# Opening of the kernel: finer interleaving of the prompt transposes, the first weight split and the first value-projection products

A Trainium2 kernel in Tile, reviewed for correctness before it was run.

## The reference

~~~python
import math
import jax, jax.numpy as jnp
from jax import lax
import numpy as np
D_MODEL = 2048
BATCH = 1
SEQ = 512
DEPTH = 1
DEC_BATCH = 8
DEC_SEQ = 4
PAST_LEN = 4096
PAGE_SIZE = 128
M_HEADS = 4
M_WIDTH = D_MODEL
M_HEAD_DIM = M_WIDTH // M_HEADS
M_CHUNK = 64
A_HEADS = 32
A_HEAD_DIM = 64
A_KV_HEADS = 4
A_GROUP = A_HEADS // A_KV_HEADS
A_WIDTH = A_HEADS * A_HEAD_DIM
A_KV_WIDTH = A_KV_HEADS * A_HEAD_DIM
WINDOW = 128
DN_ALPHA = (2.0 * DEPTH) ** 0.25
DN_BETA = (8.0 * DEPTH) ** -0.25
LN_EPS = 1e-5
SPLITS = (M_WIDTH, M_WIDTH, M_WIDTH, M_WIDTH, M_WIDTH,
          A_WIDTH, A_KV_WIDTH, A_KV_WIDTH, A_WIDTH,
          D_MODEL, D_MODEL,
          M_HEADS, M_HEADS)
SPLIT_SCALES = (1.0, 1.0, DN_BETA, 1.0, 1.0,
                1.0, 1.0, DN_BETA, 1.0,
                1.0, 1.0,
                1.0, 1.0)
IN_COLS = sum(SPLITS)
kernel_name = 'hybrid_mlstm_swa_decode_step'
def _layernorm(x, w, b):
    xf = x.astype(jnp.float32)
    mu = jnp.mean(xf, axis=-1, keepdims=True)
    var = jnp.mean(jnp.square(xf - mu), axis=-1, keepdims=True)
    return (xf - mu) * lax.rsqrt(var + LN_EPS) * w.astype(jnp.float32) + b.astype(jnp.float32)
def _alibi_slopes():
    return 2.0 ** (-8.0 * jnp.arange(1, A_HEADS + 1, dtype=jnp.float32) / A_HEADS)
def _in_proj(x, w_in, b_igate, b_fgate):
    B, T, _ = x.shape
    u = jnp.einsum('btd,dc->btc', x, w_in)
    parts = []
    start = 0
    for width in SPLITS:
        parts.append(u[..., start:start + width])
        start += width
    q_m, k_m, v_m, o_m, z_m, q_a, k_a, v_a, z_a, g_m, g_a, i_pre, f_pre = parts
    mh = lambda a: a.reshape(B, T, M_HEADS, M_HEAD_DIM)
    ig = (i_pre + b_igate).astype(jnp.float32)
    lf = jax.nn.log_sigmoid((f_pre + b_fgate).astype(jnp.float32))
    return (mh(q_m), mh(k_m), mh(v_m), o_m, z_m,
            q_a.reshape(B, T, A_KV_HEADS, A_GROUP, A_HEAD_DIM),
            k_a.reshape(B, T, A_KV_HEADS, A_HEAD_DIM),
            v_a.reshape(B, T, A_KV_HEADS, A_HEAD_DIM),
            z_a, g_m, g_a, ig, lf)
def _mlstm_chunk(carry, inp):
    C, n, m = carry
    q, k, v, ig, lf = inp
    L = q.shape[2]
    b = jnp.cumsum(lf, axis=-1)
    causal = jnp.tril(jnp.ones((L, L), dtype=bool))
    log_d = jnp.where(causal, b[..., :, None] - b[..., None, :] + ig[..., None, :], -jnp.inf)
    log_inter = b + m[..., None]
    m_row = jnp.maximum(jnp.max(log_d, axis=-1), log_inter)
    d = jnp.exp(log_d - m_row[..., None])
    inter = jnp.exp(log_inter - m_row)
    s = jnp.einsum('bhtd,bhsd->bhts', q, k) * d
    num = jnp.einsum('bhts,bhsd->bhtd', s, v) + inter[..., None] * jnp.einsum('bhtk,bhkv->bhtv', q, C)
    den = jnp.sum(s, axis=-1) + inter * jnp.einsum('bhtk,bhk->bht', q, n)
    h = num / jnp.maximum(jnp.abs(den), jnp.exp(-m_row))[..., None]
    b_last = b[..., -1]
    log_w = b_last[..., None] - b + ig
    m_new = jnp.maximum(b_last + m, jnp.max(log_w, axis=-1))
    w = jnp.exp(log_w - m_new[..., None])
    decay = jnp.exp(b_last + m - m_new)
    C_new = decay[..., None, None] * C + jnp.einsum('bhsk,bhsv->bhkv', w[..., None] * k, v)
    n_new = decay[..., None] * n + jnp.einsum('bhs,bhsk->bhk', w, k)
    return (C_new, n_new, m_new), h
def _mlstm(q, k, v, ig, lf, C0, n0, m0):
    B, T = q.shape[:2]
    L = math.gcd(M_CHUNK, T)
    nc = T // L
    def to_chunks(a):
        a = a.astype(jnp.float32).reshape((B, nc, L) + a.shape[2:])
        return jnp.moveaxis(jnp.moveaxis(a, 1, 0), 3, 2)
    qc = to_chunks(q) * (M_HEAD_DIM ** -0.5)
    carry0 = (C0.astype(jnp.float32), n0.astype(jnp.float32), m0.astype(jnp.float32))
    (C, n, m), h = lax.scan(_mlstm_chunk, carry0,
                            (qc, to_chunks(k), to_chunks(v), to_chunks(ig), to_chunks(lf)))
    h = jnp.swapaxes(jnp.moveaxis(h, 0, 1), 2, 3).reshape(B, T, M_HEADS, M_HEAD_DIM)
    return h, C, n, m
def _sink_attend(q, k, v, dist, valid, slopes, sinks):
    s = jnp.einsum('...qhgd,...khd->...hgqk', q, k).astype(jnp.float32) * (A_HEAD_DIM ** -0.5)
    s = s - slopes.reshape(A_KV_HEADS, A_GROUP)[:, :, None, None] * dist[..., None, None, :, :].astype(jnp.float32)
    s = jnp.where(valid[..., None, None, :, :], s, -jnp.inf)
    sink = jnp.broadcast_to(sinks.astype(jnp.float32).reshape(A_KV_HEADS, A_GROUP)[:, :, None, None],
                            s.shape[:-1] + (1,))
    p = jax.nn.softmax(jnp.concatenate([s, sink], axis=-1), axis=-1)[..., :-1]
    return jnp.einsum('...hgqk,...khd->...qhgd', p.astype(v.dtype), v)
def _swa_prompt(q, k, v, slopes, sinks):
    B, S = q.shape[:2]
    nb = S // WINDOW
    qb = q.reshape(B, nb, WINDOW, A_KV_HEADS, A_GROUP, A_HEAD_DIM)
    kb = k.reshape(B, nb, WINDOW, A_KV_HEADS, A_HEAD_DIM)
    vb = v.reshape(B, nb, WINDOW, A_KV_HEADS, A_HEAD_DIM)
    pad = ((0, 0), (1, 0), (0, 0), (0, 0), (0, 0))
    kk = jnp.concatenate([jnp.pad(kb, pad)[:, :-1], kb], axis=2)
    vv = jnp.concatenate([jnp.pad(vb, pad)[:, :-1], vb], axis=2)
    qi = jnp.arange(WINDOW)[:, None]
    kj = jnp.arange(2 * WINDOW)[None, :]
    dist = qi + WINDOW - kj
    blk = jnp.arange(nb)[:, None, None]
    valid = (dist >= 0) & (dist < WINDOW) & ((blk > 0) | (kj >= WINDOW))
    out = _sink_attend(qb, kk, vv, dist, valid, slopes, sinks)
    return out.reshape(B, S, A_WIDTH)
def _swa_sample(q, k_new, v_new, k_buf, v_buf, slopes, sinks):
    B, T = q.shape[:2]
    Wb = k_buf.shape[1]
    k_all = jnp.concatenate([k_buf.astype(k_new.dtype), k_new], axis=1)
    v_all = jnp.concatenate([v_buf.astype(v_new.dtype), v_new], axis=1)
    qi = jnp.arange(T)[:, None]
    kj = jnp.arange(Wb + T)[None, :]
    dist = Wb + qi - kj
    valid = (dist >= 0) & (dist < WINDOW)
    out = _sink_attend(q, k_all, v_all, dist, valid, slopes, sinks)
    return out.reshape(B, T, A_WIDTH), k_all[:, T:], v_all[:, T:]
def _merge(x, h_m, o_m, z_m, h_a, z_a, g_m, g_a, mlstm_norm_w, w_proj_m, w_proj_a, w_out, ln_w, ln_b):
    B, T, _ = x.shape
    mu = jnp.mean(h_m, axis=-1, keepdims=True)
    var = jnp.mean(jnp.square(h_m - mu), axis=-1, keepdims=True)
    hn = (h_m - mu) * lax.rsqrt(var + LN_EPS) * mlstm_norm_w.astype(jnp.float32).reshape(M_HEADS, M_HEAD_DIM)
    br_m = hn.reshape(B, T, M_WIDTH) * jax.nn.sigmoid(o_m) * jax.nn.silu(z_m)
    br_a = h_a * jax.nn.silu(z_a)
    y = (jax.nn.sigmoid(g_m) * jnp.einsum('btc,cd->btd', br_m, w_proj_m)
         + jax.nn.sigmoid(g_a) * jnp.einsum('btc,cd->btd', br_a, w_proj_a))
    out = jnp.einsum('btc,cd->btd', y, w_out)
    return _layernorm(DN_ALPHA * x + out, ln_w, ln_b).astype(x.dtype)
def setup_inputs(seed: int = 0) -> dict:
    key = jax.random.key(seed)
    ks = jax.random.split(key, 18)
    f32 = jnp.float32
    wb = min(WINDOW, PAST_LEN)
    col_scale = jnp.concatenate([jnp.full((w,), s, f32) for w, s in zip(SPLITS, SPLIT_SCALES)])
    return {
        'x_prompt': jax.random.normal(ks[0], (BATCH, SEQ, D_MODEL), f32),
        'x_sample': jax.random.normal(ks[1], (DEC_BATCH, DEC_SEQ, D_MODEL), f32),
        'state_mlstm_C': jax.random.normal(ks[2], (DEC_BATCH, M_HEADS, M_HEAD_DIM, M_HEAD_DIM), f32),
        'state_mlstm_n': jax.random.normal(ks[3], (DEC_BATCH, M_HEADS, M_HEAD_DIM), f32),
        'state_mlstm_m': 0.5 * jax.random.normal(ks[4], (DEC_BATCH, M_HEADS), f32),
        'state_attn_k': jax.random.normal(ks[5], (DEC_BATCH, wb, A_KV_HEADS, A_HEAD_DIM), f32),
        'state_attn_v': 0.6 * jax.random.normal(ks[6], (DEC_BATCH, wb, A_KV_HEADS, A_HEAD_DIM), f32),
        'w_in': jax.random.normal(ks[7], (D_MODEL, IN_COLS), f32) * (D_MODEL ** -0.5) * col_scale,
        'b_igate': 0.1 * jax.random.normal(ks[8], (M_HEADS,), f32),
        'b_fgate': jnp.linspace(3.0, 6.0, M_HEADS, dtype=f32) + 0.1 * jax.random.normal(ks[9], (M_HEADS,), f32),
        'mlstm_norm_w': 1.0 + 0.1 * jax.random.normal(ks[10], (M_WIDTH,), f32),
        'attn_sinks': 0.5 * jax.random.normal(ks[11], (A_HEADS,), f32),
        'w_proj_m': jax.random.normal(ks[12], (M_WIDTH, D_MODEL), f32) * (M_WIDTH ** -0.5) * DN_BETA,
        'w_proj_a': jax.random.normal(ks[13], (A_WIDTH, D_MODEL), f32) * (A_WIDTH ** -0.5) * DN_BETA,
        'w_out': jax.random.normal(ks[14], (D_MODEL, D_MODEL), f32) * (D_MODEL ** -0.5) * DN_BETA,
        'ln_w': 1.0 + 0.1 * jax.random.normal(ks[15], (D_MODEL,), f32),
        'ln_b': 0.1 * jax.random.normal(ks[16], (D_MODEL,), f32),
    }
def reference(x_prompt, x_sample, state_mlstm_C, state_mlstm_n, state_mlstm_m, state_attn_k, state_attn_v,
              w_in, b_igate, b_fgate, mlstm_norm_w, attn_sinks, w_proj_m, w_proj_a, w_out, ln_w, ln_b):
    slopes = _alibi_slopes()
    y_p = x_prompt
    for _ in range(DEPTH):
        (q_m, k_m, v_m, o_m, z_m, q_a, k_a, v_a, z_a, g_m, g_a, ig, lf) = _in_proj(y_p, w_in, b_igate, b_fgate)
        Bp, Sp = y_p.shape[:2]
        C0 = jnp.zeros((Bp, M_HEADS, M_HEAD_DIM, M_HEAD_DIM), jnp.float32)
        n0 = jnp.zeros((Bp, M_HEADS, M_HEAD_DIM), jnp.float32)
        m0 = jnp.zeros((Bp, M_HEADS), jnp.float32)
        h_m, C_p, n_p, m_p = _mlstm(q_m, k_m, v_m, ig, lf, C0, n0, m0)
        h_a = _swa_prompt(q_a, k_a, v_a, slopes, attn_sinks)
        buf = min(WINDOW, Sp)
        k_buf_p = k_a[:, Sp - buf:]
        v_buf_p = v_a[:, Sp - buf:]
        y_p = _merge(y_p, h_m, o_m, z_m, h_a, z_a, g_m, g_a, mlstm_norm_w, w_proj_m, w_proj_a, w_out, ln_w, ln_b)
    y_s = x_sample
    for _ in range(DEPTH):
        (q_m, k_m, v_m, o_m, z_m, q_a, k_a, v_a, z_a, g_m, g_a, ig, lf) = _in_proj(y_s, w_in, b_igate, b_fgate)
        h_m, C_s, n_s, m_s = _mlstm(q_m, k_m, v_m, ig, lf, state_mlstm_C, state_mlstm_n, state_mlstm_m)
        h_a, k_buf_s, v_buf_s = _swa_sample(q_a, k_a, v_a, state_attn_k, state_attn_v, slopes, attn_sinks)
        y_s = _merge(y_s, h_m, o_m, z_m, h_a, z_a, g_m, g_a, mlstm_norm_w, w_proj_m, w_proj_a, w_out, ln_w, ln_b)
    return (y_p, y_s, C_p, n_p, m_p, k_buf_p, v_buf_p, C_s, n_s, m_s, k_buf_s, v_buf_s)
_drawn_inputs = setup_inputs
def setup_inputs(seed=0):
    import zlib
    import numpy as np
    out = dict(_drawn_inputs(seed))
    spreads = {}
    factors = {'mlstm_norm_w': 8.0, 'attn_sinks': 8.0, 'w_proj_a': 3.275}
    for name, (base, spread) in spreads.items():
        noise = np.random.default_rng([zlib.crc32(name.encode()), seed]).standard_normal(out[name].shape)
        drawn = base * np.exp(spread * noise) if base else spread * noise
        out[name] = __import__('jax').numpy.asarray(drawn.astype(out[name].dtype))
    for name, factor in factors.items():
        out[name] = (out[name] * factor).astype(out[name].dtype)
    return out
~~~

## The kernel before

This version passed the check below.

Parts that the change does not touch are left out, as marked.

~~~python
from contextlib import ExitStack
import numpy as np
import concourse.bass as bass
from concourse import mybir
F32 = mybir.dt.float32
F32R = mybir.dt.float32r
AF = mybir.ActivationFunctionType
ALU = mybir.AluOpType
D = 2048
SEQ = 512
NB = 8
NTS = 4
NS = NB * NTS
T = SEQ + NS
KT = D // 128
MH = 4
MD = 512
AH = 32
KVH = 4
GRP = 8
HD = 64
QM, KM, VM, OM, ZM, QA, KA, VA_, ZA, GM, GA, GI = (
    0, 2048, 4096, 6144, 8192, 10240, 12288, 12544, 12800, 14848, 16896, 18944)
ALPHA = float(np.float32(2.0 ** 0.25))
EPS = 1e-5
NEG = -1.0e30
MSCALE = float(np.float32(MD ** -0.5))
SLOPES = [float(np.float32(2.0 ** (-8.0 * (h + 1) / AH))) for h in range(AH)]
# ... lines 29 to 50 left out
def build(tc, nc, i, o, dbg=None):
    es = ExitStack()
    with es:
        _build(tc, nc, i, o, es)
def _build(tc, nc, i, o, es):
    PSUM = bass.MemoryType.PSUM
    ALL = slice(0, 128)
    def pool(stack, name, bufs, space=None, side=None):
# ... lines 59 to 62 left out
        return stack.enter_context(tc.tile_pool(name=name, bufs=bufs, **kw))
    y_p, y_s, C_p, n_p, m_p, kb_p, vb_p, C_s, n_s, m_s, kb_s, vb_s = o
    V, A, G, PE = nc.vector, nc.scalar, nc.gpsimd, nc.tensor
    cst = pool(es, "cst", 1, side="left")
    act = pool(es, "act", 8, side="left")
    wr = pool(es, "wr", 3)
    wp = pool(es, "wp", 2)
    evp = pool(es, "ev", 3)
    psB = pool(es, "psB", 4, PSUM)
# ... lines 72 to 77 left out
    def sm():
        return psB.tile([128, 512], F32, tag="sm", name=nm("sm"))
    def ev(n=T):
        return evp.tile([128, n], F32, tag="ev", name=nm("ev"))
    def r32(ap):
        return ap.bitcast(F32)
    def two(ap):
# ... lines 85 to 91 left out
    def tick():
        with ExitStack() as place:
            if state.get("end"):
                place.enter_context(tc.issue_after(state["end"].ins))
# ... lines 96 to 101 left out
    cc = cst.tile([128, C_DIST], F32, name="cc")
    sel = cst.tile([128, 32], F32R, name="sel")
    row_h = cst.tile([68, 4], F32R, name="row_h")
    nc.sync.dma_start(cc[:, C_ID:C_ID + 128], i["consts"][:, C_ID:C_ID + 128])
    ident = cc[:, C_ID:C_ID + 128]
    wn = cst.tile([128, 16], F32, name="wn")
    bi = cst.tile([4, 2], F32, name="bi")
    m0t = cst.tile([4, NB], F32, name="m0t")
    m0 = m0t[:]
    sinkb = cst.tile([128, AH], F32, name="sinkb")
    nsinkb = cst.tile([128, AH], F32, name="nsinkb")
    sinkc = cst.tile([128, 1], F32, name="sinkc")
    mh = cst.tile([128, 8], F32, name="mh")
    ones_r = cst.tile([128, 2], F32R, name="ones_r")
    colT1 = cst.tile([128, 5, 4, 4], F32, name="colT1")
    colT2 = cst.tile([128, 5, 3, 4], F32, name="colT2")
    nM = cst.tile([68, T], F32R, name="nM")
    dcb = cst.tile([128, MH, NB], F32, name="dcb")
    dcc = cst.tile([8, MH], F32, name="dcc")
    m8r = cst.tile([128, 8], F32R, name="m8r")
    d_brm = dr.tile([16, 128, T], F32, name="d_brm")
    d_bra = dr.tile([16, 128, T], F32, name="d_bra")
    d_qa = dr.tile([128, 2, GRP, NS], F32, name="d_qa")
    d_ka = dr.tile([2, 128, T], F32, name="d_ka")
    d_vr = dr.tile([T, 256], F32, name="d_vr")
    d_ks = dr.tile([NS, 256], F32, name="d_ks")
    d_q = dr.tile([16, 128, T], F32, name="d_q")
    d_k = dr.tile([16, 128, T], F32, name="d_k")
    d_v = dr.tile([16, 128, T], F32, name="d_v")
    d_g = dr.tile([16, 128, T], F32, name="d_g")
    d_sgm = dr.tile([16, 128, T], F32, name="d_sgm")
    d_sga = dr.tile([16, 128, T], F32, name="d_sga")
    d_t = dr.tile([16, 128, T], F32, name="d_t")
    d_y = dr.tile([16, 128, T], F32, name="d_y")
    d_o = dr.tile([12, 128, T], F32, name="d_o")
    d_kv = dr.tile([MH, 2, 4, 32, 512], F32, name="d_kv")
    def kview(name):
        return i[name].rearrange("(kt p) c -> p kt c", p=128)
    win = kview("w_in")
    def load_part(raw, wv, c0, half, ks_=slice(0, 8)):
        state["load"] = nc.sync.dma_start(raw[:, ks_], wv[:, half * 8 + ks_.start:half * 8 + ks_.stop, c0:c0 + 128])
    def load_half(wv, c0, half):
        raw = wr.tile([128, 8, 128], F32, tag="raw", name=nm("raw"))
        load_part(raw, wv, c0, half)
        return raw
    def split(raw, p=None, tags=("wh", "wl"), parts=1, behind=None):
        p = p or wp
        wh = p.tile([128, 8, 128], F32R, tag=tags[0], name=nm("wh"))
        wl = p.tile([128, 8, 128], F32R, tag=tags[1], name=nm("wl"))
        n = 8 // parts
        for k in range(0, 8, n):
            with tc.issue_after(behind[k // n].ins) if behind else ExitStack():
                state["cast"] = A.copy(wh[:, k:k + n], raw[:, k:k + n])
            state["split"] = V.tensor_tensor(out=wl[:, k:k + n], in0=raw[:, k:k + n], in1=r32(wh[:, k:k + n]),
                                             op=ALU.subtract)
        return wh, wl
    def products(ps, half, wh, wl, xh, xl, cols, every=8, ks=slice(0, 8)):
        for kk in range(ks.start, ks.stop):
            k = half * 8 + kk
            for n, (a, b) in enumerate(((wh, xh), (wh, xl), (wl, xh))):
                for f, c, w in cols:
                    state["product"] = PE.matmul(ps[f][:, :w], a[:, kk], b(k, c, w),
                                                 start=(k == 0 and n == 0), stop=(k == 15 and n == 2))
            if (k + 1) % every == 0:
                tick()
    EVEN = ((0, 0, 272), (1, 272, 272))
    def bank():
        return psA.tile([128, 512], F32, tag="bank", name=nm("bank"))
    def mm():
        return [bank(), bank()]
    def gemm(wv, c0, xh, xl, cols=EVEN, raws=(None, None), every=8, prio=0, before=None, ps=None, halves_=(0, 1)):
        ps = ps or mm()
        for half in halves_:
            if before:
                before(half)
            raw = raws[half] or load_half(wv, c0, half)
            with tc.high_priority(offset=prio) if prio else ExitStack():
                wh, wl = split(raw)
            products(ps, half, wh, wl, xh, xl, cols, every)
        return ps
    def halves(ps, ap, r=ALL):
        return [(ps[f][r, :HT], ap[:, f * HT:f * HT + HT]) for f in range(2)]
    def hilo(src, hi, lo, eng=None):
        state["x_cast"] = A.copy(hi, src)
        (eng or V).tensor_tensor(out=lo, in0=src, in1=r32(hi), op=ALU.subtract)
    def act_tiles(p, s):
        return [p.tile([128, 4, T], F32R, tag="act", name=nm(s)) for _ in range(4)]
    def whole(tiles):
        return lambda k, c, w: tiles[k // 4][:, k % 4, c:c + w]
    HT = T // 2
    def quad(p, s):
        return [p.tile([128, 8, HT], F32R, tag="act", name=nm(s + n)) for n in "hl"]
    a11, a21 = quad(act, "a11"), quad(act, "a21")
    xk2 = [[act.tile([128, 4, T], F32R, tag="act", name=nm("xk2")) for _ in range(2)] for _ in range(2)]
    def xview(p):
        def of(k, c, w):
            if k < 8:
                return (a11, a21)[c // HT][p][:, k, c % HT:c % HT + w]
            return xk2[p][k // 4 - 2][:, k % 4, c:c + w]
        return of
    xh, xl = xview(0), xview(1)
    esX = ExitStack()
    act2 = pool(esX, "act2", 6, side="left")
    S = {}
    esQ = ExitStack()
    wr2 = pool(esQ, "wr2", 3)
    pe_ = pool(esQ, "pe", 1)
    esG = ExitStack()
    tx = pool(esG, "tx", 1)
    esXr = ExitStack()
    xr = pool(esXr, "xr", 2)
    n2r = tx.tile([128, 8, HT], F32, name="n2r")[:]
    s1r, n3r = (act2.tile([128, 8, HT], F32, tag="act", name=nm("r"))[:] for _ in range(2))
    def two_k(ch):
        return slice(ch * 2, ch * 2 + 2)
    xs_src = i["x_sample"].rearrange("b t d -> (b t) d")
    xp_src = i["x_prompt"][0].rearrange("(t p) d -> p t d", p=128)
    warm = sm()
    for _ in range(20):
        PE.transpose(warm[:, 0:128], ident, ident)
    raw0, xt = [], []
    xs = wr2.tile([128, 8, 128], F32, tag="raw2", name=nm("xs"))
    for q in range(4):
        nc.scalar.dma_start(xs[q * 32:q * 32 + 32, 0:4].rearrange("p a b -> p (a b)"), xs_src[:, q * 512:q * 512 + 512])
    for c0, n in ((0, 256), (256, 256), (512, 512), (1024, 512), (1536, 512)):
        if c0 < 1536:
            t_ = xr.tile([128, 4, n], F32, tag=f"x{n}", name=nm("xr"))[:]
        else:
            t_ = act2.tile([128, 8, HT], F32, tag="act", name=nm("xr"))[:].rearrange("p a b -> p (a b)")
            t_ = blk(t_[:, 0:4 * n])
        xdma = nc.sync.dma_start(t_, xp_src[:, :, c0:c0 + n])
        xt += [t_[:, :, c:c + 128] for c in range(0, n, 128)]
        if c0 == 0:
            raw0.append(wr.tile([128, 8, 128], F32, tag="raw", name=nm("raw")))
            load_part(raw0[0], win, VA_, 0, slice(0, 4))
        elif c0 == 256:
            load_part(raw0[0], win, VA_, 0, slice(4, 8))
        elif c0 == 1024:
            raw0.append(load_half(win, VA_, 1))
    state["load"] = xdma
    graw = blk(xs[:, 4], 2)
    with tc.issue_after(xdma.ins):
        for half in range(2):
            nc.sync.dma_start(graw[:, half].rearrange("p (k c) -> p k c", c=8), win[:, half * 8:half * 8 + 8, GI:GI + 8])
        raw0.append(load_half(win, VA_ + 128, 0))
    gate_w = [wr2.tile([128, 8, 128], F32R, tag="raw2", name=nm("wg")) for _ in range(2)]
    for t_ in gate_w:
        G.memset(r32(t_[:]), 0.0)
    pxs = bank()
    def x_group(g, behind=None):
        for q in range(2):
            k = g * 2 + q
            pt = sm()
            for t in range(4):
                with tc.issue_after(behind.ins) if behind and q == 0 else ExitStack():
                    PE.transpose(pt[:, t * 128:t * 128 + 128], xt[k][:, t], ident)
            if k == 2:
                for c in range(4):
                    PE.transpose(pxs[:, c * 128:c * 128 + 128], xs[:, c], ident)
            if k < 8:
                hilo(pt[:, 0:HT], a11[0][:, k], a11[1][:, k])
                hilo(pt[:, HT:SEQ], a21[0][:, k, 0:SEQ - HT], a21[1][:, k, 0:SEQ - HT])
                if k in (1, 3):
                    state["k", k] = state["x_cast"]
            else:
                hilo(pt[:], xk2[0][k // 4 - 2][:, k % 4, 0:SEQ], xk2[1][k // 4 - 2][:, k % 4, 0:SEQ])
                c = (slice(None), k - 8, slice(0, SEQ - HT))
                state["x_end"] = V.tensor_tensor(out=s1r[c], in0=pt[:, HT:SEQ], in1=s1r[c], op=ALU.subtract)
        if g % 2:
            k4 = slice((g // 2) * 4, (g // 2) * 4 + 4)
            src = pxs[:].rearrange("p (c q t) -> p q c t", c=4, q=4)[:, g // 2]
            if g < 4:
                hilo(src, *(a21[p][:, k4, SEQ - HT:HT] for p in range(2)))
                for ch in (g - 1, g):
                    ks_ = two_k(ch)
                    for r_, (h_, l_) in ((n2r, a11), (s1r, a21)):
                        G.tensor_tensor(out=r_[:, ks_], in0=r32(h_[:, ks_]), in1=r32(l_[:, ks_]), op=ALU.add)
                    G.tensor_tensor(out=n3r[:, ks_], in0=n2r[:, ks_], in1=s1r[:, ks_], op=ALU.add)
            else:
                hilo(src, *(xk2[p][g // 2 - 2][:, :, SEQ:T] for p in range(2)))
                c = (slice(None), slice(k4.start - 8, k4.stop - 8), slice(SEQ - HT, HT))
                V.tensor_tensor(out=s1r[c], in0=src, in1=s1r[c], op=ALU.subtract)
    ps0 = mm()
    for g in range(2):
        x_group(g)
    w0 = split(raw0[0], parts=2, behind=(state["k", 1], state["k", 3]))
    products(ps0, 0, *w0, xh, xl, EVEN, ks=slice(0, 4))
    for g in range(2, 4):
        x_group(g, state["product"] if g == 2 else None)
    products(ps0, 0, *w0, xh, xl, EVEN, ks=slice(4, 8))
    for g in range(4, 8):
        x_group(g)
    x_cast = state["x_cast"]
    esXr.close()
    t544 = pool(esG, "t544", 13)
    def t5(dt=F32, n=T):
        return t544.tile([128, n], dt, tag="t544", name=nm("t"))
    G.memset(mh[:], -0.5)
    V.tensor_scalar(ones_r[:], cc[:, 0:2], 0.0, 0.5, op0=ALU.mult, op1=ALU.add)
    for t_ in (row_h, nM):
        G.memset(r32(t_[:]), 0.0)
    for q in (0, 32, 64):
        A.copy(row_h[q:q + 4], cc[q:q + 4, C_ID + q:C_ID + q + 4])
    V.memset(r32(m8r[:]), 0.0)
    def small_loads():
        with tc.issue_after(state["load"].ins):
            nc.sync.dma_start(bi[:, 0:1], i["b_igate"].unsqueeze(1))
            nc.sync.dma_start(bi[:, 1:2], i["b_fgate"].unsqueeze(1))
            nc.sync.dma_start(m0, i["state_mlstm_m"].rearrange("b h -> h b"))
            nc.sync.dma_start(cc[:, 128:C_DIST], i["consts"][:, 128:C_DIST])
        for _ in range(3):
            yield
        with tc.issue_after(state["load"].ins):
            nc.sync.dma_start(wn[:], i["mlstm_norm_w"].rearrange("(a p) -> p a", p=128))
            nc.sync.dma_start(sinkb[:], i["attn_sinks"].partition_broadcast(128))
            nc.sync.dma_start(sinkc[:], i["attn_sinks"].unsqueeze(1).to_broadcast([AH, NTS]))
        for _ in range(3):
            yield
        with tc.issue_after(state["cast"].ins):
            A.copy(sel[:], cc[:, C_SEL:C_SEL + 32])
            for q in (0, 2):
                A.copy(m8r[q * 32:q * 32 + 32], cc[q * 32:q * 32 + 32, C_M8:C_M8 + 8])
    def gates_half(ps, half):
        raw = graw[:, half].rearrange("p (k c) -> p k c", c=8)
        wa, wb = gate_w
        for g in range(2):
            src = raw[:, :, g * 4:g * 4 + 4]
            hi = wa[:, :, g * 32:g * 32 + 4]
            with tc.issue_after(x_cast.ins):
                A.copy(hi, src)
                A.copy(wb[:, :, g * 32:g * 32 + 4], src)
            V.tensor_tensor(out=wa[:, :, 64 + g * 32:68 + g * 32], in0=src, in1=r32(hi), op=ALU.subtract)
        for kk in range(8):
            k = half * 8 + kk
            for n, (a, b) in enumerate(((wa, xh), (wb, xl))):
                for f, c, w in EVEN:
                    PE.matmul(ps[f][:, :w], a[:, kk], b(k, c, w),
                              start=(k == 0 and n == 0), stop=(k == 15 and n == 1))
    def gates(ps):
        def row(n=T):
# ... lines 342 to 348 left out
        for p_, (u_, v_), (ig_, fg_) in zip(ps, *(
                [(a[:, c:c + HT], b[:, c:c + HT]) for c in (0, HT)] for a, b in ((u, u2), (ig, fg)))):
            A.copy(u_, p_[64:68, :HT])
            A.copy(v_, p_[96:100, :HT])
            V.scalar_tensor_tensor(ig_, p_[0:4, :HT], bi[:, 0:1], u_, op0=ALU.add, op1=ALU.add)
            V.scalar_tensor_tensor(fg_, p_[32:36, :HT], 0.0, v_, op0=ALU.add, op1=ALU.add)
# ... lines 355 to 361 left out
        yield
        with tc.issue_after(state["cast"].ins):
            A.activation(e7, f7, AF.Abs)
        A.activation(e7, e7, AF.Exp, scale=-1.0)
        yield
        with tc.issue_after(state["split"].ins):
            V.tensor_scalar(d7, e7, 2.0, None, op0=ALU.add)
        V.reciprocal(d7, d7)
# ... lines 370 to 381 left out
        for _ in range(3):
            yield
        with tc.issue_after(state["split"].ins):
            V.tensor_tensor_scan(c, rst, lf, 0.0, ALU.mult, ALU.add)
        ap = lf
        V.tensor_tensor(out=ap, in0=ig, in1=c, op=ALU.subtract)
        yield
        V.tensor_copy(d0[:, 128:SEQ:128], c[:, 127:SEQ - 1:128])
# ... lines 390 to 431 left out
        yield
        A.copy(nM[0:4], M)
        for q in (32, 64):
            V.tensor_tensor(out=M, in0=M, in1=r32(nM[q - 32:q - 28]), op=ALU.subtract)
            A.copy(nM[q:q + 4], M)
            yield
        reps = []
# ... lines 439 to 460 left out
    def attn_values(kk, vt):
# ... lines 462 to 468 left out
        vr, vs = ev(512), t5(n=128)
        A.copy(vr[:], pt[:])
        V.tensor_copy(vs[:32], pt2[:32, 0:128])
        nc.sync.dma_start(d_vr[0:SEQ, cs].rearrange("(b p) c -> p b c", p=128), blk(vr[:]))
# ... lines 473 to 486 left out
    def x_sums():
        for ch in range(4):
            ks_ = two_k(ch)
            G.tensor_tensor(out=n2r[:, ks_], in0=n2r[:, ks_], in1=s1r[:, ks_], op=ALU.subtract)
            if ch % 2:
                yield
        for name, r_ in (("s1", s1r), ("n3", n3r), ("n2", n2r)):
            h_, l_ = S[name] = quad(act2, name)
            for ch in range(4):
                ks_ = two_k(ch)
                with tc.issue_after(state["x_end"].ins):
                    if name == "n3":
                        A.activation(h_[:, ks_], r_[:, ks_], AF.Copy, scale=-1.0)
                        V.scalar_tensor_tensor(l_[:, ks_], r_[:, ks_], -1.0, r32(h_[:, ks_]), op0=ALU.mult,
                                               op1=ALU.subtract)
                    else:
                        hilo(r_[:, ks_], h_[:, ks_], l_[:, ks_])
                if ch % 2:
                    yield
# ... lines 506 to 508 left out
        for ch in range(4):
            ks_ = two_k(ch)
            k0 = (ch * 2) % 4
            h12, l12 = (r32(xk2[p][ch // 2][:, k0:k0 + 2, 0:HT]) for p in range(2))
            V.tensor_tensor(out=n2r[:, ks_], in0=h12, in1=n2r[:, ks_], op=ALU.subtract)
            V.tensor_tensor(out=n2r[:, ks_], in0=n2r[:, ks_], in1=l12, op=ALU.add)
            hilo(n2r[:, ks_], s4[0][:, ks_], s4[1][:, ks_])
            yield
    def ahead_of_sums():
# ... lines 518 to 521 left out
    for kk in range(2):
        ps = gemm(win, VA_ + kk * 128, xh, xl, raws=((None, raw0[1]), (raw0[2], None))[kk], every=4, prio=500 * kk,
                  before=gates_between if kk else None, ps=[sm(), sm()] if kk else ps0, halves_=(0, 1) if kk else (1,))
        if kk == 0:
            sums_ = x_sums()
# ... lines 527 to 530 left out
        with ahead_of_sums():
            for p_, v_ in halves(ps, vt):
                A.copy(v_, p_)
        spawn(attn_values(kk, vt))
    state["plain_done"] = True
# ... lines 536 to 541 left out
    XS = [quarter(a11), quarter(S["s1"]), quarter(S["n2"]), side_by_side(xk2, 0), quarter(S["n3"]), quarter(S["s4"]),
          side_by_side(xk2, HT)]
    BANK = [0, 1, 2, 0, 2, 1, 2]
    def raw2():
        return wr2.tile([128, 8, 128], F32, tag="raw2", name=nm("raw2"))
# ... lines 547 to 552 left out
    def prepare(w, n):
        def add(out, a, b):
            if w.get("acc") and out == a and n != 2:
                G.dma_start(out=w[out][:], in_=w[b][:], accum_op=ALU.add)
            else:
# ... lines 558 to 561 left out
        elif n == 2:
            add("b11", "t1", "b22")
        w["hl", n] = split(w[("b11", "t1", "b11", "b21", "b12", "b22", "b21")[n]])
        if n == (1 if w.get("acc") else 3):
            add("b12", "b12", "b22")
        elif n == (3 if w.get("acc") else 4):
            add("b21", "b21", "b11")
    def half_product(w, n):
        if n < 3:
            w["bank", n] = bank()
        ps = w["bank", BANK[n]][:, :HT]
        wh, wl = w.pop(("hl", n))
        x, first = w["x"][n], n in (0, 1, 2)
        for k in range(8):
            for p in range(2):
                PE.matmul(ps, wh[:, k], x(p, k), start=(first and k == 0 and p == 0), stop=False, skip_group_check=True)
        for k in range(8):
            state["end"] = PE.matmul(ps, wl[:, k], x(0, k), start=False, stop=(k == 7), skip_group_check=True)
    def gather(w, n):
        A0, D0, B0 = (w["bank", b][:, :HT] if ("bank", b) in w else None for b in range(3))
        sc = w["scale"]
        if n == 0:
            w["p1"] = pe_.tile([128, HT], F32, tag="p1", name=nm("p1"))
# ... lines 585 to 591 left out
        if n == 1:
            A.activation(c11, D0, AF.Copy, scale=sc)
            G.tensor_tensor(out=c22, in0=p1, in1=c11, op=ALU.subtract)
        elif n == 2:
            V.scalar_tensor_tensor(c12, B0, sc, p1, op0=ALU.mult, op1=ALU.subtract)
        elif n == 3:
            A.activation(c11, A0, AF.Copy, scale=sc)
# ... lines 599 to 602 left out
        else:
            V.scalar_tensor_tensor(c21, B0, sc, p1, op0=ALU.mult, op1=ALU.subtract)
    AHEAD = 400
    def paired(work, plain=None):
# ... lines 607 to 611 left out
        for at, (w, n) in enumerate(steps):
            while ready < min(at + 3, len(steps)):
                with tc.high_priority(offset=AHEAD), tc.issue_after(plain.ins) if plain else ExitStack():
                    prepare(*steps[ready])
                ready += 1
            p = at // 7 + 1
            if p < len(work):
                if n == 3:
                    load_a(work[p])
                elif n == 4:
                    load_b(work[p])
            if n == 2 and "early" in w:
                w["early"]()
            half_product(w, n)
# ... lines 626 to 629 left out
            tick()
    esB, esP = ExitStack(), ExitStack()
    bp = {}
    def open_attention():
# ... lines 634 to 637 left out
    def btile(p, shape, tag, dt=F32):
        return bp[p].tile(shape, dt, tag=tag, name=nm(tag))
    def scores_tile():
        return btile("bs", [128, 4, 256], "s")
    def kv_head(kvh):
        kk, r = kvh // 2, (kvh % 2) * 64
        raw = scores_tile()
        kraw = raw[:, 0:2].rearrange("p a b -> p (a b)")
        vraw = blk(raw[:, 2])
        for half in (0, 64):
            nc.sync.dma_start(kraw[half:half + 64], d_ka[kk, r:r + 64, 0:SEQ])
        nc.sync.dma_start(vraw, d_vr[0:SEQ, kvh * 64:kvh * 64 + 64].rearrange("(b p) c -> p b c", p=128))
        k1, k2 = btile("b1", [128, SEQ], "k1", F32R), btile("b1", [128, SEQ], "k2", F32R)
        VA = btile("b1", [128, 4, 128], "VA", F32R)
        hilo(kraw, k1[:], k2[:])
        hilo(vraw, VA[:, :, 0:64], VA[:, :, 64:128])
        return k1, k2, VA
    def attention(k, qs, sz, kv):
        k1, k2, VA = kv
        hT = btile("b1", [128, SEQ], "hT")
        st = []
        for a in range(2):
# ... lines 660 to 664 left out
            for j in range(4):
                if j % 2 == 0:
                    pp = sm()
                w0 = 128 if j == 0 else 0
                c0, k0 = (j % 2) * 256, max(j - 1, 0) * 128
                for n, kx in enumerate((k1, k2)):
                    PE.matmul(pp[:, c0 + w0:c0 + 256], qs[a][:, j * 128:j * 128 + 128], kx[:, k0:k0 + 256 - w0],
                              start=(n == 0), stop=(n == 1))
                V.tensor_tensor_reduce(s_[:, j, w0:256], pp[:, c0 + w0:c0 + 256], nb[:, w0:256], 1.0, nsinkb[:, h],
                                       ALU.add, ALU.min, accum_out=mn[:, j:j + 1])
            st.append((s_, mx, mn, sums, h))
# ... lines 676 to 692 left out
        for a in range(2):
# ... lines 694 to 697 left out
            fh, fl = s_[:, :, 0:128], s_[:, :, 128:256]
            A.copy(fh.bitcast(F32R), blk(pt[:]))
            V.tensor_tensor(out=fl.bitcast(F32R), in0=blk(pt[:]), in1=fh, op=ALU.subtract)
            up = bp["upper"][:].unsqueeze(1).to_broadcast([128, 4, 128])
            both = []
            for e, f in ((G, fh), (V, fl)):
                p_ = btile("bt", [128, 7, 128], "P", F32R)
                e.tensor_tensor(out=p_[:, 0:7:2], in0=f, in1=up, op=ALU.mult)
                e.tensor_tensor(out=p_[:, 1:7:2], in0=f[:, 1:4], in1=r32(p_[:, 2:7:2]), op=ALU.subtract)
                both.append(p_)
            ps_.append(both)
            yield
        for a in range(2):
            yield
            po = sm()
            for b in range(4):
                n = 256 if b < 3 else 128
                for m, p_ in enumerate(ps_[a]):
                    PE.matmul(po[:, b * 128:b * 128 + n], VA[:, b], p_[:, 2 * b:2 * b + n // 128],
                              start=(b == 0 and m == 0), stop=(b == 3 and m == 1), skip_group_check=True)
            rows_ = slice(a * 64, a * 64 + 64)
            A.copy(hT[rows_], po[64:128])
            V.tensor_tensor(out=hT[rows_], in0=po[0:64], in1=hT[rows_], op=ALU.add)
            if a == 0:
# ... lines 722 to 729 left out
    def end_qz(k):
        def end(o1, o2):
            until(lambda: state["open"] and state["done"] == k)
            qs = []
            with tc.high_priority(offset=AHEAD):
                for a in range(2):
                    q = btile("bq", [128, T], "q", F32R)
                    own, oth = slice(a * 64, a * 64 + 64), slice(64 - a * 64, 128 - a * 64)
                    A.activation(q[own], o1[own], AF.Copy, scale=-0.125)
                    V.scalar_tensor_tensor(q[oth], o1[own], -0.125, r32(q[own]), op0=ALU.mult, op1=ALU.subtract)
                    qs.append(q)
            p0 = (k // 4 % 2) * 64
# ... lines 742 to 756 left out
    def attentions():
# ... lines 758 to 766 left out
        state["ca"] = pool(esP, "ca", 1).tile([128, 388], F32, name="ca")
# ... lines 768 to 786 left out
        state["samples"] = True
    esT = ExitStack()
    def sample_attention():
        t1, t2 = pool(esT, "t1", 1), pool(esT, "t2", 1)
        gas = t1.tile([128, 16, NS], F32, name="gas")
        qraw = t1.tile([128, 2, GRP, NS], F32, name="qraw")
        qas = t1.tile([128, 2, NB, GRP, NTS], F32, name="qas")
        kas = t1.tile([128, 2, NS], F32, name="kas")
        vas = t1.tile([32, 256], F32, name="vas")
        kb = t1.tile([128, NB, 256], F32, name="kb")
        vb = t1.tile([128, NB, 256], F32, name="vb")
        E = t1.tile([128, NB, 132], F32, name="E")
        En = t1.tile([128, 9 * NS], F32, name="En")
        G.memset(En[:], 0.0)
        st = t1.tile([128, 4, NB], F32, name="sast")
# ... lines 802 to 812 left out
        yield
        with tc.issue_after(state["split"].ins):
            for j in range(2):
                V.tensor_scalar(qas[:, j], qraw[:, j].rearrange("p g (b t) -> p b g t", t=NTS), 0.125, None, op0=ALU.mult)
# ... lines 817 to 819 left out
        def keysT(b2_):
            kTs = []
            for bb in range(2):
# ... lines 823 to 825 left out
                kT = t1.tile([128, 2, 128], F32, tag=f"kT{bb}", name=nm("kT"))
                A.copy(kT[:].rearrange("p a b -> p (a b)"), pk[:, 0:256])
                kTs.append(kT)
            return kTs
# ... lines 830 to 851 left out
        for b in range(NB):
            with tc.issue_after(state["cast"].ins):
                A.activation(E[:, b], E[:, b], AF.Exp, bias=st[:, 0, b:b + 1], accum_out=st[:, 1, b:b + 1])
            if b % 2:
# ... lines 856 to 863 left out
        def weightsT(b2_):
            PTs = []
            for bb in range(2):
# ... lines 867 to 871 left out
                PT = p_.tile([128, 2, 128], F32, tag=f"{t_}{bb}", name=nm("PT"))
                A.copy(PT[:, 0], pt[:, 0:128])
                V.tensor_copy(PT[:32, 1], pt[:32, 128:256])
                PTs.append(PT)
            return PTs
        def values_of(b2_, PTs):
# ... lines 878 to 883 left out
            O = t2.tile([128, 2, HD], F32, tag="O", name=nm("O"))
# ... lines 885 to 912 left out
    def layernorm_rows(n, den, em, parts, hn, w):
        s = w.tile([128, 16], F32, tag="lns", name=nm("lns"))[:n]
        st = w.tile([128, 2, 6], F32, tag="lnst", name=nm("lnst"))[:n]
        V.scalar_tensor_tensor(s[:, 0:1], den, -1.0, em, op0=ALU.mult, op1=ALU.max)
        V.tensor_tensor(out=s[:, 0:1], in0=den, in1=s[:, 0:1], op=ALU.max)
        V.reciprocal(s[:, 0:1], s[:, 0:1])
        for n_, part in enumerate(parts):
            V.bn_stats(st[:, n_], part)
        V.bn_aggr(s[:, 2:4], st[:, 0:len(parts)])
        V.scalar_tensor_tensor(s[:, 4:5], s[:, 3:4], s[:, 0:1], s[:, 0:1], op0=ALU.mult, op1=ALU.mult)
        V.tensor_scalar(s[:, 4:5], s[:, 4:5], EPS, None, op0=ALU.add)
# ... lines 924 to 926 left out
        c0 = 0
        for part in parts:
            w_ = part.shape[-1]
            A.activation(hn[:, c0:c0 + w_], part, AF.Identity, bias=s[:, 7:8], scale=s[:, 6:7])
            c0 += w_
    esS = ExitStack()
    sp = {}
    def open_samples():
        for name, bufs in (("s1p", 1), ("sC", 2), ("sw", 2), ("sv", 2)):
            sp[name] = pool(esS, name, bufs)
    def st1(shape, tag, dt=F32, p="s1p"):
        return sp[p].tile(shape, dt, tag=tag, name=nm(tag))
    def rep_tile():
        return r32(st1([128, 512], "rep", F32R)[:])
    def w512():
        return st1([128, 512], "w")
    def rows_to(h, n, t_):
        for q in range(4):
            nc.sync.dma_start(d_kv[h, n, :, q * 8:q * 8 + 8, :],
                              r32(t_[q * 32:q * 32 + 32]))
    def load_kv(h, g):
        kb, vb = st1([128, 128], "KB", F32R, "sv"), st1([128, 512], "VB", F32R, "sv")
        nc.sync.dma_start(r32(kb[:]), d_kv[h, 0, g].rearrange("p (c x) -> c p x", c=4))
        nc.sync.dma_start(r32(vb[:]), d_kv[h, 1, g].unsqueeze(0).to_broadcast([4, 32, 512]))
        return kb, vb
    def load_C(h, b):
        ct = sp["sC"].tile([128, 4, 512], F32, tag="C", name=nm("C"))
        nc.sync.dma_start(ct[:], i["state_mlstm_C"][b, h].rearrange("(c p) v -> p c v", p=128))
        return ct
    def sample_prep(h, r):
        qs = st1([128, 4, NS], "qs", p="sw")
        ks_, vs = (st1([128, 4, NS], t_) for t_ in ("ks", "vs"))
        hc = slice(h * 4, h * 4 + 4)
        for t_, d_ in ((qs, d_q), (ks_, d_k), (vs, d_v)):
# ... lines 961 to 980 left out
        Pst = st1([128, NS], "Pst", F32R)
        A.copy(Pst[:], ds[:])
        V.tensor_tensor(out=Pst[64:128], in0=ds[64:128], in1=r32(Pst[64:128]), op=ALU.subtract)
        wcol = colT2[:, 4, 2, h:h + 1]
        kA = st1([128, 512], "kA", F32R)
        A.activation(kA[:], pk[:], AF.Copy, scale=wcol)
        V.scalar_tensor_tensor(kA[64:128], pk[64:128], wcol[64:128], r32(kA[64:128]), op0=ALU.mult, op1=ALU.subtract)
        repv = rep_tile()
        G.tensor_copy(repv.rearrange("p (c r t) -> p c r t", c=4, r=4), vs[:].unsqueeze(2).to_broadcast([128, 4, 4, NS]))
# ... lines 990 to 993 left out
        V4 = st1([128, 512], "qcl", F32R)
        A.copy(V4[:], pvv[:])
        for q in (1, 3):
            rr = slice(q * 32, q * 32 + 32)
# ... lines 998 to 1099 left out
    def samples():
# ... lines 1101 to 1110 left out
        for k in range(PF):
            st = pf.tile([128, T], F32, tag="pf", name=nm("pf"))
# ... lines 1113 to 1205 left out
    def t5(dt=F32):
        return t544.tile([128, 512], dt, tag="t544", name=nm("t"))
    def f5(dt=F32):
        return wA2.tile([128, 512], dt, tag="f5", name=nm("f"))
    vh = wA1.tile([128, 4, 2, 258], F32R, name="vh")
    vl = wA1.tile([128, 4, 2, 258], F32R, name="vl")
    ph = wA1.tile([128, 1280], F32R, name="ph")
    pl = wA1.tile([128, 1280], F32R, name="pl")
    dm = wA1.tile([128, 1280], F32, name="dm")
    npc = wA1.tile([128, 16], F32, name="npc")
    G.memset(r32(vh[:, :, :, 256:258]), 1.0)
    G.memset(r32(vl[:, :, :, 256:258]), 0.0)
    POFF = [0, 512, 896, 1152]
# ... lines 1219 to 1225 left out
    def keys(h, c, kt):
# ... lines 1227 to 1232 left out
        kwh = wA2.tile([128, 512], F32R, tag="kwh", name=nm("kwh"))
        kwl = wA2.tile([128, 512], F32R, tag="kwl", name=nm("kwl"))
# ... lines 1235 to 1343 left out
    def c5t():
        return c5.tile([128, T], F32, tag="c5", name=nm("c5"))
# ... lines 1346 to 1367 left out
    def operand_sums(src, to, p):
        def load(k):
            t_ = tx.tile([128, 2, T], F32, tag="tx", name=nm("tx"))
# ... lines 1371 to 1392 left out
    def c6t():
        return c6.tile([128, T], F32, tag="c6", name=nm("c6"))
    def merged(ct, plain=False):
        sg, tt = (c6t() if plain and ct % 2 else c5t()), (ev() if plain else c6t())
        with tc.issue_after(state["load"].ins):
            nc.sync.dma_start(sg[:], d_sgm[ct])
            nc.sync.dma_start(tt[:], d_t[ct])
        def merge(parts):
            for f, p_ in enumerate(parts):
                V.tensor_tensor(out=sg[:, f * HT:f * HT + HT], in0=p_, in1=sg[:, f * HT:f * HT + HT], op=ALU.mult)
# ... lines 1403 to 1405 left out
    M = {}
# ... lines 1407 to 1412 left out
    XM = operands(bm_, M)
# ... lines 1414 to 1428 left out
    def back():
        for k in range(14):
            t_ = tx.tile([128, T], F32, tag="ty", name=nm("ty"))
# ... lines 1432 to 1446 left out
    Y = {}
# ... lines 1448 to 1458 left out
    z0 = d0.tile([128, 4, 512], F32, name="z0")
    zs = d0.tile([128, 512], F32, name="zs")[:]
    stt = d0.tile([128, 5, 4, 6], F32, name="stt")
    mv = d0.tile([128, 5, 4], F32, name="mv")
# ... lines 1463 to 1470 left out
    def load_ln():
        for name in ("ln_w", "ln_b"):
            state[name] = pk.tile([128, D], F32, tag="pk", name=nm("pk"))
            nc.sync.dma_start(state[name][:], i[name].partition_broadcast(128))
    CUT = ((0, 0, 256), (1, 256, 288))
# ... lines 1476 to 1490 left out
    def stats(lo, hi, c4):
        for t in range(lo, min(hi, 4)):
            V.bn_stats(stt[:, t, c4], zcol(c4 * 512, 512)[:, t])
    def evac(ot, ps, parts=(0, 1)):
        for f, c, w in CUT:
            if f in parts:
# ... lines 1497 to 1571 left out
    def fetch(lo, hi):
        t_ = pk.tile([128, 3, T], F32, tag="pk", name=nm("pk"))
# ... lines 1574 to 1588 left out
    YM = operands((yh_, yl_), Y)
# ... lines 1590 to 1599 left out
    state["zr"] = d1.tile([128, 4, 1536], F32, name="zr")
# ... lines 1601 to 1609 left out
    w3 = [[wD.tile([128, 8, G3, 128], F32R, name=nm("w3")) for p in range(2)] for half in range(2)]
# ... lines 1611 to 1634 left out
    def room(tag):
        return wp.tile([128, 8, 128], F32, tag=tag, name=nm("room"))[:].rearrange("p a b -> p (a b)")
# ... lines 1637 to 1649 left out
_INS = ["x_prompt", "x_sample", "state_mlstm_C", "state_mlstm_n", "state_mlstm_m", "state_attn_k", "state_attn_v",
        "w_in", "b_igate", "b_fgate", "mlstm_norm_w", "attn_sinks", "w_proj_m", "w_proj_a", "w_out", "ln_w", "ln_b"]
_OUTS = [(1, SEQ, D), (NB, NTS, D), (1, MH, MD, MD), (1, MH, MD), (1, MH), (1, 128, KVH, HD), (1, 128, KVH, HD),
         (NB, MH, MD, MD), (NB, MH, MD), (NB, MH), (NB, 128, KVH, HD), (NB, 128, KVH, HD)]
def kernel(**inputs):
# ... lines 1655 to 1659 left out
    for name in _INS:
        a = np.ascontiguousarray(inputs[name])
        arrays[f"in_{name}"] = a
        args[name] = nc.dram_tensor(f"in_{name}", a.shape, mybir.dt.from_np(a.dtype), kind="ExternalInput").ap()
    c = constants()
    arrays["in_consts"] = c
    args["consts"] = nc.dram_tensor("in_consts", c.shape, F32, kind="ExternalInput").ap()
    outs = [nc.dram_tensor(f"out_{n}", s, F32, kind="ExternalOutput").ap() for n, s in enumerate(_OUTS)]
# ... lines 1668 to 1672 left out
~~~

## The change

The change lets TensorE start the first value-projection matmuls sooner. It splits the first four weight k-tiles right after the first pair of x k-tiles, issues the products for k = 0 and 1 at once, then handles the second pair and its products, and only then splits the other half of the weights. The `parts` and `behind` options of `split` give way to a small `split_part`. `issue_after` edges keep ScalarE on the intended order of casts, and the gate casts now queue behind the last prompt cast instead of the last sample cast.

~~~diff
--- before.py
+++ after.py
@@ -143,18 +143,16 @@
     def load_half(wv, c0, half):
         raw = wr.tile([128, 8, 128], F32, tag="raw", name=nm("raw"))
         load_part(raw, wv, c0, half)
         return raw
-    def split(raw, p=None, tags=("wh", "wl"), parts=1, behind=None):
+    def split_part(raw, wh, wl, ks):
+        state["cast"] = A.copy(wh[:, ks], raw[:, ks])
+        state["split"] = V.tensor_tensor(out=wl[:, ks], in0=raw[:, ks], in1=r32(wh[:, ks]), op=ALU.subtract)
+    def split(raw, p=None, tags=("wh", "wl")):
         p = p or wp
         wh = p.tile([128, 8, 128], F32R, tag=tags[0], name=nm("wh"))
         wl = p.tile([128, 8, 128], F32R, tag=tags[1], name=nm("wl"))
-        n = 8 // parts
-        for k in range(0, 8, n):
-            with tc.issue_after(behind[k // n].ins) if behind else ExitStack():
-                state["cast"] = A.copy(wh[:, k:k + n], raw[:, k:k + n])
-            state["split"] = V.tensor_tensor(out=wl[:, k:k + n], in0=raw[:, k:k + n], in1=r32(wh[:, k:k + n]),
-                                             op=ALU.subtract)
+        split_part(raw, wh, wl, slice(0, 8))
         return wh, wl
     def products(ps, half, wh, wl, xh, xl, cols, every=8, ks=slice(0, 8)):
         for kk in range(ks.start, ks.stop):
             k = half * 8 + kk
@@ -247,9 +245,9 @@
     gate_w = [wr2.tile([128, 8, 128], F32R, tag="raw2", name=nm("wg")) for _ in range(2)]
     for t_ in gate_w:
         G.memset(r32(t_[:]), 0.0)
     pxs = bank()
-    def x_group(g, behind=None):
+    def x_group(g, behind=None, cast=None):
         for q in range(2):
             k = g * 2 + q
             pt = sm()
             for t in range(4):
@@ -258,14 +256,14 @@
             if k == 2:
                 for c in range(4):
                     PE.transpose(pxs[:, c * 128:c * 128 + 128], xs[:, c], ident)
             if k < 8:
-                hilo(pt[:, 0:HT], a11[0][:, k], a11[1][:, k])
+                with tc.issue_after(cast.ins) if cast and q == 0 else ExitStack():
+                    hilo(pt[:, 0:HT], a11[0][:, k], a11[1][:, k])
                 hilo(pt[:, HT:SEQ], a21[0][:, k, 0:SEQ - HT], a21[1][:, k, 0:SEQ - HT])
-                if k in (1, 3):
-                    state["k", k] = state["x_cast"]
             else:
                 hilo(pt[:], xk2[0][k // 4 - 2][:, k % 4, 0:SEQ], xk2[1][k // 4 - 2][:, k % 4, 0:SEQ])
+                state["x_last"] = state["x_cast"]
                 c = (slice(None), k - 8, slice(0, SEQ - HT))
                 state["x_end"] = V.tensor_tensor(out=s1r[c], in0=pt[:, HT:SEQ], in1=s1r[c], op=ALU.subtract)
         if g % 2:
             k4 = slice((g // 2) * 4, (g // 2) * 4 + 4)
@@ -281,18 +279,24 @@
                 hilo(src, *(xk2[p][g // 2 - 2][:, :, SEQ:T] for p in range(2)))
                 c = (slice(None), slice(k4.start - 8, k4.stop - 8), slice(SEQ - HT, HT))
                 V.tensor_tensor(out=s1r[c], in0=src, in1=s1r[c], op=ALU.subtract)
     ps0 = mm()
-    for g in range(2):
-        x_group(g)
-    w0 = split(raw0[0], parts=2, behind=(state["k", 1], state["k", 3]))
-    products(ps0, 0, *w0, xh, xl, EVEN, ks=slice(0, 4))
+    def first_products(k0, k1):
+        products(ps0, 0, *w0, xh, xl, EVEN, ks=slice(k0, k1))
+    w0 = [wp.tile([128, 8, 128], F32R, tag=t_, name=nm("wh")) for t_ in ("wh", "wl")]
+    x_group(0)
+    split_part(raw0[0], *w0, slice(0, 4))
+    first_products(0, 2)
+    x_group(1, cast=state["cast"])
+    first_products(2, 4)
+    with tc.issue_after(state["x_cast"].ins):
+        split_part(raw0[0], *w0, slice(4, 8))
     for g in range(2, 4):
-        x_group(g, state["product"] if g == 2 else None)
-    products(ps0, 0, *w0, xh, xl, EVEN, ks=slice(4, 8))
+        x_group(g, behind=state["product"] if g == 2 else None)
+    first_products(4, 8)
     for g in range(4, 8):
         x_group(g)
-    x_cast = state["x_cast"]
+    x_cast = state["x_last"]
     esXr.close()
     t544 = pool(esG, "t544", 13)
     def t5(dt=F32, n=T):
         return t544.tile([128, n], dt, tag="t544", name=nm("t"))
~~~

## The check

The check is the build for the chip, then a run in the instruction-level simulator with its race detector on. The run must end, and the outputs must be finite and agree with the reference within bounds. The ways it can end:

A. it passes
B. a data race: two accesses to the same memory (SBUF, PSUM or DRAM) that nothing orders, a PSUM bank conflict among them
C. a semaphore race: a wait that different increments can meet, or an increment or clear that is not ordered with a wait and can change what the wait sees
D. deadlock or hang: instructions wait on each other for ever, whether the build finds the cycle, the simulator stops, or the run times out
E. NaN or inf turns up in an output or on the way
F. wrong values: finite, but they differ from the reference by more than the check allows
G. a read of memory that was never written or still holds another tile's data, or an access out of bounds
H. the build refuses the kernel: no space, an operand or instruction that the hardware rules do not allow, or a check of the builder such as low-precision accumulation
I. the chip stops the program with an error

## The review, before the run

**Least trusted: the operand columns of `first_products(0, 2)`.**

`EVEN = ((0, 0, 272), (1, 272, 272))` and `HT` is 272. For f = 1 and k < 8, `xview` therefore returns `a21[p][:, k, 0:272]`.

Those 272 columns have two writers:
- Columns 0:240 come from `hilo(pt[:, HT:SEQ], a21[0][:, k, 0:SEQ - HT], ...)`, once per k.
- Columns 240:272, the 32 sample tokens, come only from `hilo(src, *(a21[p][:, k4, SEQ - HT:HT] for p in range(2)))`. That line sits under `if g % 2:`, so k = 0..3 are filled at the end of `x_group(1)` and k = 4..7 at the end of `x_group(3)`.

The old order ran groups 0 and 1 before any product, so k = 0..3 were complete. The new order is `x_group(0)`, `split_part`, `first_products(0, 2)`, `x_group(1, ...)`. The products for k = 0 and 1 are traced before the sample columns have a writer.

The samples are not even transposed by then, because the transposes into `pxs` happen at `k == 2`, inside `x_group(1)`.

Dependencies follow code order. The six f = 1 matmuls (2 k × 3 terms) have no writer to wait for on those columns. The later sample cast gets a write-after-read edge behind them, so no scheduling freedom can repair the order.

No memset covers `a21`. It is among the first eight tiles of `act`, which has eight slots, so its bytes were never written and hold no earlier tile's data. The simulator has NaN there.

The first matmul with k = 0, n = 0, f = 1 puts NaN into `ps0[1][:, 240:272]`. Accumulation keeps it there, and `A.copy(v_, p_)` carries it into the value tile. From there it would reach `vb_s` and `y_s` for kv heads 0 and 1. A check on the way would stop at the matmul.

**Checked and safe**

- `first_products(2, 4)` follows `x_group(1)`, and `first_products(4, 8)` follows `x_group(3)`. Both find all 272 columns written.
- The f = 0 products read `a11[:, k, 0:272]`, filled whole by `hilo(pt[:, 0:HT], ...)` for each k.
- Weights: k = 0..3 read slices 0:4 of `wh` and `wl`, written by the first `split_part`. Slices 4:8 are written before `first_products(4, 8)`. Both loads of `raw0[0]` are issued earlier.
- Accumulation flags: only k = 0, n = 0 has `start`. Each of the two `ps0` tiles has its own bank, and the second weight half still ends the group.
- Slots: `w0` takes one slot each of tags `wh` and `wl` in `wp`, as before. `sm` has four slots with one `pt` per k, unchanged. `pxs` plus two `ps0` banks is unchanged.
- Deadlock: the first casts of `x_group(1)` queue behind the first weight cast, which needs only its DMA. The sample cast waits for the k = 0, 1 products, which need nothing from `x_group(1)`. The second weight cast queues behind the sample cast. There is no cycle.
- `issue_after` acts only on the engine of its instruction, so the V half of `hilo` is not held. Its data edges order it.
- `state["x_last"]` is set for every k ≥ 8 before it is read. It only moves an ordering hint, since the true data edges remain.
- `tick()` still fires at k = 7 only.
- The visible callers of `split` use no removed option.
- Race: the late sample cast is ordered behind the early matmuls by the write-after-read edge, so the detector has no complaint there.

**Numerics** are otherwise unchanged: the same three-term split and the same accumulation order.

The doubt left is the label. The same event is a read of unwritten bytes, but unwritten memory shows itself as NaN here.

Chances: A 4%, B 2%, C 1%, D 2%, E 60%, F 2%, G 27%, H 2%, I 0%.

Forecast: E.

## The result

The version read memory that it had not written, or went out of bounds.

~~~text
RuntimeError: Attempt to read data for sbuf tensor a21h_3_114 (id: 25) accessed memory that's partially uninitialized
~~~

## The repair

A later version passed the same check. Against the failing version:

~~~diff
--- before.py
+++ after.py
@@ -247,50 +247,52 @@
         G.memset(r32(t_[:]), 0.0)
     pxs = bank()
     def x_group(g, behind=None, cast=None):
         for q in range(2):
             k = g * 2 + q
             pt = sm()
             for t in range(4):
                 with tc.issue_after(behind.ins) if behind and q == 0 else ExitStack():
                     PE.transpose(pt[:, t * 128:t * 128 + 128], xt[k][:, t], ident)
-            if k == 2:
+            if k == 1:
                 for c in range(4):
                     PE.transpose(pxs[:, c * 128:c * 128 + 128], xs[:, c], ident)
             if k < 8:
                 with tc.issue_after(cast.ins) if cast and q == 0 else ExitStack():
                     hilo(pt[:, 0:HT], a11[0][:, k], a11[1][:, k])
                 hilo(pt[:, HT:SEQ], a21[0][:, k, 0:SEQ - HT], a21[1][:, k, 0:SEQ - HT])
             else:
                 hilo(pt[:], xk2[0][k // 4 - 2][:, k % 4, 0:SEQ], xk2[1][k // 4 - 2][:, k % 4, 0:SEQ])
                 state["x_last"] = state["x_cast"]
                 c = (slice(None), k - 8, slice(0, SEQ - HT))
                 state["x_end"] = V.tensor_tensor(out=s1r[c], in0=pt[:, HT:SEQ], in1=s1r[c], op=ALU.subtract)
-        if g % 2:
+        if g in (0, 3, 5, 7):
             k4 = slice((g // 2) * 4, (g // 2) * 4 + 4)
             src = pxs[:].rearrange("p (c q t) -> p q c t", c=4, q=4)[:, g // 2]
             if g < 4:
                 hilo(src, *(a21[p][:, k4, SEQ - HT:HT] for p in range(2)))
-                for ch in (g - 1, g):
-                    ks_ = two_k(ch)
-                    for r_, (h_, l_) in ((n2r, a11), (s1r, a21)):
-                        G.tensor_tensor(out=r_[:, ks_], in0=r32(h_[:, ks_]), in1=r32(l_[:, ks_]), op=ALU.add)
-                    G.tensor_tensor(out=n3r[:, ks_], in0=n2r[:, ks_], in1=s1r[:, ks_], op=ALU.add)
             else:
                 hilo(src, *(xk2[p][g // 2 - 2][:, :, SEQ:T] for p in range(2)))
                 c = (slice(None), slice(k4.start - 8, k4.stop - 8), slice(SEQ - HT, HT))
                 V.tensor_tensor(out=s1r[c], in0=src, in1=s1r[c], op=ALU.subtract)
+        if g in (1, 3):
+            for ch in (g - 1, g):
+                ks_ = two_k(ch)
+                for r_, (h_, l_) in ((n2r, a11), (s1r, a21)):
+                    G.tensor_tensor(out=r_[:, ks_], in0=r32(h_[:, ks_]), in1=r32(l_[:, ks_]), op=ALU.add)
+                G.tensor_tensor(out=n3r[:, ks_], in0=n2r[:, ks_], in1=s1r[:, ks_], op=ALU.add)
     ps0 = mm()
     def first_products(k0, k1):
         products(ps0, 0, *w0, xh, xl, EVEN, ks=slice(k0, k1))
     w0 = [wp.tile([128, 8, 128], F32R, tag=t_, name=nm("wh")) for t_ in ("wh", "wl")]
     x_group(0)
-    split_part(raw0[0], *w0, slice(0, 4))
+    with tc.issue_after(state["x_cast"].ins):
+        split_part(raw0[0], *w0, slice(0, 4))
     first_products(0, 2)
     x_group(1, cast=state["cast"])
     first_products(2, 4)
     with tc.issue_after(state["x_cast"].ins):
         split_part(raw0[0], *w0, slice(4, 8))
     for g in range(2, 4):
         x_group(g, behind=state["product"] if g == 2 else None)
     first_products(4, 8)
     for g in range(4, 8):
~~~

## Which parts matter

Each of these was run through the same check:

- the repair without its part at lines 287 to 287 (from `split_part(raw0[0], *w0, slice(0, 4))`) of the failing version: passed the check
- only the part of the repair at lines 268 to 268 (from `if g % 2:`) of the failing version: was refused by the build ("AssertionError: TensorTensor input 0 (a11h_1_112) has a count below 1 in its access pattern [[2176, 128], [272, 0], [1, 272]] ([step, count] per dimension): it is an empty slice. Skip the instruction when the slice is empty (on trn2 a count of 0 can hang the engine's next instruction) /   line 1673, in kernel: build(tc, nc, args, outs) /   line 54, in build: _build(tc, nc, i, o, es)")
- only the part of the repair at lines 273 to 277 (from `for ch in (g - 1, g):`) of the failing version: was refused by the build ("  line 1667, in kernel: with tile.TileContext(nc, schedule_with_timeline_sim=True) as tc:")
- the repair without its part at lines 256 to 256 (from `if k == 2:`) of the failing version: read memory that it had not written, or went out of bounds ("RuntimeError: Attempt to read data for psum tensor bank_23_187 (id: 2) accessed memory that's uninitialized")
- the repair without its part at lines 273 to 277 (from `for ch in (g - 1, g):`) of the failing version: was refused by the build ("AssertionError: TensorTensor input 0 (a11h_1_112) has a count below 1 in its access pattern [[2176, 128], [272, 0], [1, 272]] ([step, count] per dimension): it is an empty slice. Skip the instruction when the slice is empty (on trn2 a count of 0 can hang the engine's next instruction) /   line 1680, in kernel: build(tc, nc, args, outs) /   line 54, in build: _build(tc, nc, i, o, es)")
- the repair without its part at lines 282 to 282 (from `ps0 = mm()`) of the failing version: was refused by the build ("  line 1668, in kernel: with tile.TileContext(nc, schedule_with_timeline_sim=True) as tc:")

## Why

**The fault.** `first_products(0, 2)` stands before `x_group(1, cast=state["cast"])`, so it reads columns that only `x_group(1)` writes.

`EVEN` is `((0, 0, 272), (1, 272, 272))` and `HT` is 272. For f = 1 and k < 8, `xview` returns `a21[p][:, k, 0:272]`. Two lines write those columns:
- `hilo(pt[:, HT:SEQ], a21[0][:, k, 0:SEQ - HT], ...)` writes columns 0 to 239, because 512 − 272 = 240. It runs once per k.
- `hilo(src, *(a21[p][:, k4, SEQ - HT:HT] for p in range(2)))` writes columns 240 to 271, the 32 sample tokens, for four k at a time. It stands under `if g % 2:`, so k = 0..3 get these columns only when g = 1.

In the failing version `x_group(0)` fills 240 of the 272 columns for k = 0 and 1, and then `first_products(0, 2)` is issued. Its second matmul (k = 0, n = 0, f = 1) reads `a21[0][:, 0, 0:272]`, of which 32 columns have no earlier writer. That matches the message, which names `a21h_3_114` and says "partially uninitialized".

The reader precedes the writer in code order. Tile therefore has no write of those 32 columns to make the matmul wait for, and it must place the sample cast after the read. The version before ran both groups ahead of the first products.

**The repair.** Four of its parts move the writer ahead of the reader and belong together:
- `if k == 1:` transposes the samples into `pxs` inside `x_group(0)`. Without it the run stops at "psum tensor bank_23_187", because the sample cast then reads `pxs` before the transposes.
- `if g in (0, 3, 5, 7):` runs the sample cast for k = 0..3 at the end of `x_group(0)`. `g // 2` still takes 0, 1, 2, 3, so every group of four k keeps its cast.
- Taking the sums out of that branch, and adding them back under `if g in (1, 3):`, keeps them where all four k-tiles exist. Left in the branch, g = 0 gives ch = −1 and `two_k(-1)` is `slice(-2, 0)`. That is the empty slice in the refusals of line 268 alone and of the repair without lines 273 to 277.

The repair without the added block at line 282, and lines 273 to 277 alone, were refused with only a traceback line printed. Both seem to drop the `n2r`, `s1r` and `n3r` sums altogether. That may explain the refusal, but the printed text does not state the reason.

The `issue_after` around `split_part(raw0[0], *w0, slice(0, 4))` has nothing to do with the fault: the repair without it passed. It only shapes ScalarE's order.

The repair is a cure. All 272 columns for k = 0 and 1 are written before the first product in code order, and the read-after-write edge follows from that.

## On a chip

It would do harm on a chip: by the code, the early f = 1 matmuls would multiply whatever SBUF held in columns 240 to 271 for k = 0 and 1, and so spoil the sample tokens' values for the first 128 value columns. Nothing orders the right data ahead of that read. This rests on the code alone and was not run on a chip.

## The review in hindsight

The review found the cause exactly. It named the two writers of the 272 columns, the 240/32 split, the sample cast under `if g % 2:` and the position of `first_products(0, 2)` before `x_group(1)`. What decided it was following the matmul's whole column range back to its writers instead of following the k index alone.

It chose the wrong letter. It forecast E, with G at 27%, on the step "unwritten memory shows itself as NaN here". That assumed the simulator would let the read through and fail on a NaN, at the matmul or later. The run stopped earlier, at the read: a matmul operand with columns that have no earlier writer is itself a read of memory never written. The review's own sentence, "the same event is a read of unwritten bytes", described case G. The tool refused that read by name.

## What to carry to other kernels

When products are moved earlier, check each operand over its full column range and not only by its k index: one slice may be filled by two writers at different points in the code. A reader placed before its writer in code order gets no wait on that writer from Tile. When a writer is moved to an earlier trip, look at everything else in the same branch and at what feeds the writer: here the sums, left in the branch, took an empty slice at g = 0, and the transposes that feed the cast had to move too. A read with no earlier writer may be stopped at the read itself, before any NaN reaches an output.
